# A change to a kernel

A Trainium2 kernel in raw Bass. Each change is traced through the code before it is run; then its result is given, and at the end why.

## The inputs

From the reference program:

~~~python
D_MODEL = 1024
BATCH = 1
SEQ = 512
DEPTH = 2
HEAD_DIM = 64
MLA_HEADS = 6
MLA_NOPE = 64
MLA_ROPE = 32
MLA_V = 64
MLA_Q_LORA = 256
MLA_KV_LORA = 128
NSA_HEADS = 6
NSA_KV_HEADS = 2
NSA_GROUP = NSA_HEADS // NSA_KV_HEADS
NSA_BRANCHES = 3
CMP_LEN = 32
CMP_STRIDE = 16
CMP_HIDDEN = 128
SEL_LEN = 64
SEL_TOPK = 16
WINDOW = 512
SB_HEADS = 4
D_MIX = MLA_HEADS * MLA_V + NSA_HEADS * HEAD_DIM + SB_HEADS * HEAD_DIM
D_FF = 2816
ROPE_THETA = 500000.0
PARTIAL_ROT = HEAD_DIM // 4
Q_BLOCK = 128
EPS = 1e-6
NEG_INF = -1e30
FORCE_SCORE = 1e4
NSA_KV_W = NSA_KV_HEADS * HEAD_DIM
IN_WIDTHS = (MLA_Q_LORA, MLA_KV_LORA, MLA_ROPE,
             NSA_HEADS * HEAD_DIM,
             NSA_KV_W, NSA_KV_W, NSA_KV_W, NSA_KV_W, NSA_KV_W, NSA_KV_W,
             NSA_HEADS * NSA_BRANCHES,
             SB_HEADS * HEAD_DIM, SB_HEADS * HEAD_DIM, SB_HEADS * HEAD_DIM)
D_IN = sum(IN_WIDTHS)
DEPTH_2 = 1
CHUNK = 128
GM_GROUPS = 8
GM_GROUP_DIM = 64
WINDOW_2 = 128
Q_HEADS = 8
def setup_inputs(seed=0):
    out = dict(first_inputs(seed))
    for name, value in second_inputs(seed + 1).items():
        if name != "x":
            out[name + "_2"] = value
    return out
def setup_inputs(seed=0):
    import zlib
    import numpy as np
    out = dict(_drawn_inputs(seed))
    spreads = {}
    factors = {'mla_q_norm': 5.514,
     'mla_kv_norm': 4.479,
     'nsa_gate_bias': 4.326,
     'nsa_cmp_pos_k': 8.0,
     'ffn2_norm': 2.926,
     'attn_norm_g_2': 3.288,
     'gm_v_norm_g_2': 6.896,
     'gm_b_spatial_2': 6.128,
     'attn_sinks_2': 61.112,
     'ffn_norm_g_2': 2.679,
     'router_group_b_2': 3.308,
     'router_expert_b_2': 32.913}
    for name, (base, spread) in spreads.items():
        noise = np.random.default_rng([zlib.crc32(name.encode()), seed]).standard_normal(out[name].shape)
        drawn = base * np.exp(spread * noise) if base else spread * noise
        out[name] = __import__('jax').numpy.asarray(drawn.astype(out[name].dtype))
    for name, factor in factors.items():
        out[name] = (out[name] * factor).astype(out[name].dtype)
    return out
~~~

## The kernel

This version passes the check below. Parts that the changes do not touch are left out, as marked.

~~~python
from contextlib import ExitStack
import numpy as np
import concourse.bass as bass
from concourse import mybir
ALU = mybir.AluOpType
ACT = mybir.ActivationFunctionType
AX = mybir.AxisListType
F32 = mybir.dt.float32
F32R = mybir.dt.float32r
P = 128
S = 512
D = 1024
KC = D // P
# ... lines 14 to 18 left out
FS = 256
# ... lines 20 to 25 left out
for _name, _n in (("ident", 128), ("ones", 128), ("negones", 128), ("negtri", 128), ("causal", 128),
                  ("strict", 128), ("tril", 128), ("r_mla", 96), ("r_nsa", 128), ("cos_mla", 512),
                  ("sin_mla", 512), ("cos_nsa", 512), ("sin_nsa", 512), ("cmp_mask", 4 * 31),
                  ("cmp_valid", 4), ("desc4", 4), ("desc16", 16), ("group_rows", 4 * 128),
                  ("bucket_rows", 384), ("window_row", 384), ("tok_ids", 16), ("iota", 128)):
# ... lines 31 to 102 left out
HEADS = [("mla", h) for h in range(6)] + [("nsa", h) for h in range(6)]
SB_HEADS = 4
T_LIN = len(MIX)
OUT_SEQ = [("p", 0), ("p", 1), ("p", 2), ("p", 3), ("sb", 0), ("p", 4), ("sb", 1), ("p", 5), ("p", 6), ("sb", 2),
           ("sb", 3), ("p", 7)] + [("q", c) for c in range(KC)]
OUT_T = {j: T_LIN + len(HEADS) + i for i, j in enumerate(OUT_SEQ)}
# ... lines 109 to 116 left out
LAST_TICKET = {}
for _i, _j in enumerate(MIX):
    if _j[2] is not None:
        LAST_TICKET[_j[2]] = _i
MIX_DMAS = [1, 3, 4, 3, 1, 2, 1, 1, 1, 1, 2, 2, 1, 1, 1, 1, 1, 1, 1]
W_OUT0 = 14
NLM = len(MIX_DMAS)
COMPRESS_AFTER = {("sk", 1): (1, 0, 8), ("rope", 8): (1, 8, 16), ("sv", 1): (0, 0, 8), ("rope", 11): (0, 8, 16)}
GELU_IN_AT = {("rope", 9): 1, ("rope", 0): 0}
GELU_AT = {("sv", 1): 1, ("uq", 2): 0}
# ... lines 127 to 135 stand in the diff
SB_PLACE = {0: (0, 0), 1: (1, P), 2: (2, 0), 3: (1, 0)}
UNITS = []
for _kind, _h in HEADS:
    for _i in range(TB):
# ... lines 140 to 144 left out
SWA_UNITS = [(h, i) for h in range(8) for i in range(TB)]
NX = 16
XF = 512
# ... lines 148 to 156 left out
def build(nc, a, out):
    with ExitStack() as ctx:
        def sb(name, shape):
            return ctx.enter_context(nc.sbuf_tensor(name, shape, F32))
        def sem(name):
            return ctx.enter_context(nc.semaphore(name))
        const = sb("const", [P, _CN])
        def cst(name, rows=P, lo=0, hi=None):
            c0, c1 = _CONST[name]
            return const[0:rows, c0 + lo:(c1 if hi is None else c0 + hi)]
# ... lines 167 to 173 left out
        slot = [sb(f"weights{s}", [P, 2048]) for s in range(3)]
# ... lines 175 to 177 left out
        et = sb("exp_tile", [P, 2, S])
        rt = sb("recip_tile", [P, S])
# ... lines 180 to 210 left out
        rank = sb("rank", [P, 2, TB])
# ... lines 212 to 217 left out
        eps_sq = sb("eps_sq", [P, 1])
# ... lines 219 to 259 left out
        ws_T = et[:, :, :].rearrange("p a (b c) -> p (a b) c", c=P)
# ... lines 261 to 310 left out
        out_hi = [split_at(f"out_hi{j}", [P, 1536], "arena", 3072 + 1536 * j) for j in range(2)]
        out_lo = [split_at(f"out_lo{q}", [P, 1536], "weights", 2048 * q) for q in range(3)]
        LOAD_COLS = [KC * w for w in (256, 224, 256, 256, 256, 256, 128, 256, 256, 256)]
        acc = [ctx.enter_context(nc.psum_tensor(f"acc{i}", [P, S], F32)) for i in range(2)]
        score = [ctx.enter_context(nc.psum_tensor(f"score{i}", [P, S], F32)) for i in range(4)]
        turn = [ctx.enter_context(nc.psum_tensor(f"turn{i}", [P, S], F32)) for i in range(2)]
# ... lines 317 to 328 left out
        w_loaded = [sem(f"w_loaded{s}") for s in range(3)]
        small_loaded = sem("small_loaded")
        acc_full = sem("acc_full")
        acc_free = [sem(f"acc_free{i}") for i in range(2)]
# ... lines 333 to 336 left out
        rstd_ready = sem("rstd_ready")
        h_ready = sem("h_ready")
# ... lines 339 to 444 left out
        def full_at(l, base, n):
            return at(l, TLF, base + n + 1)
# ... lines 447 to 459 left out
        w_in, w_out = dmajor("w_in"), dmajor("w_out")
# ... lines 461 to 463 left out
        x_in = arena[:, 0:4096].rearrange("p (b d) -> p b d", d=D)
# ... lines 465 to 470 left out
        def s3(s, c, n):
            return slot[s][:, 0:c * n].rearrange("p (c n) -> p c n", n=n)
        SECOND = ([("u", 0), ("u", 256), ("v", 0), ("v", 256), ("q", 0), ("q", 256), ("kv", 0)]
                  + [("gate", c) for c in range(0, 2048, 256)]
                  + [("pa", 0), ("pa", 512), ("pb", 0), ("pb", 512)]
# ... lines 476 to 484 stand in the diff
                 + [("gate", c, 7 + c // 2) for c in range(6, 16)]
                 + [("pa", c, 15 + c // 4) for c in range(8)]
                 + [("pb", c, 17 + c // 4) for c in range(8)]
                 + [("wo", c, 19 + c // 2) for c in range(8)]
                 + [("route", 0, None), ("routet", 0, None), ("rank", 0, None)])
        NT2 = len(SEC_T)
        assert NSEC % 3 == 2
        T2 = {(n, i): j for j, (n, i, _) in enumerate(SEC_T)}
        LAST2 = {ld: j for j, (_, _, ld) in enumerate(SEC_T) if ld is not None}
        SV_STEP = 12
        block = ctx.enter_context(nc.Block())
        @block.sync
        def _(sp):
            sp.dma_start(x_in, x_tok).then_inc(x_loaded, 16)
            sp.dma_start(const[:, :], a["const"]).then_inc(x_loaded, 16)
            with nc.allow_non_contiguous_dma(reason="small parameter vectors, once"):
                for i, name in enumerate(("ffn1_norm", "mix_norm", "ffn2_norm")):
# ... lines 502 to 530 left out
            def ffn(l, ph):
                def load(s, sl, ap):
                    if not isinstance(sl, int) or sl > 0 or ph == 0:
                        sp.wait_ge(w_split[s], slices_at(l, ph, sl))
                    else:
                        sp.wait_ge(acc_full, mix_full(l, W_DONE[s]))
                    sp.dma_start(s3(s, KC, FS) if s < 2 else s3(2, 2, D), ap).then_inc(w_loaded[s], 16)
# ... lines 538 to 543 left out
            def mix_loads(l):
                wi = w_in[l]
                def cols(s, c0, n, at_=0, w=256):
                    sp.dma_start(s3(s, KC, w)[:, :, at_:at_ + n], wi[:, :, c0:c0 + n]).then_inc(w_loaded[s], 16)
                for n in range(NLM):
# ... lines 549 to 551 left out
                    else:
                        if n - 3 < N_SPLIT:
                            sp.wait_ge(mix_w_split, at(l, N_SPLIT, n - 2))
                        else:
                            sp.wait_ge(acc_full, mix_full(l, LAST_TICKET[n - 3] + 1))
# ... lines 557 to 577 left out
                    elif n == 4:
                        cols(s, C_VC, 256)
                    elif n == 5:
                        cols(s, C_VS, 128)
                        cols(s, C_VW, 128, at_=128)
                    elif n == 6:
                        cols(s, C_KW, 128, w=128)
                    elif n == 7:
                        cols(s, C_SQ, 256)
                    elif n == 8:
                        cols(s, C_SK, 256)
                    elif n == 9:
                        cols(s, C_SV, 256)
                    elif n == 12:
                        sp.dma_start(s3(s, 2, 576), w_uq[l]).then_inc(w_loaded[s], 16)
                    elif n == 13:
                        sp.dma_start(s3(s, 1, 768), w_ukv[l]).then_inc(w_loaded[s], 16)
                    elif n < 12:
# ... lines 596 to 604 stand in the diff
                ffn(l, 0)
                mix_loads(l)
                ffn(l, 1)
            L = DEPTH
# ... lines 609 to 611 left out
            for n, (name, c0) in enumerate(SECOND):
# ... lines 613 to 615 left out
                else:
                    sp.wait_ge(acc_full, full_at(L, 0, LAST2[n - 3] + 1))
                if name == "q":
                    for c in range(2):
                        for g in range(2):
                            h = c0 // 128 + c + 4 * g
                            sp.dma_start(s3(s, KC, 256)[:, :, 128 * c + 64 * g:128 * c + 64 * g + 64],
                                         w_in2[:, :, 1024 + HD * h:1024 + HD * h + HD]).then_inc(w_loaded[s], 16)
                elif name in ("pa", "pb"):
                    sp.dma_start(s3(s, 4, 512), (w_pa if name == "pa" else w_pb)[:, :, c0:c0 + 512]
                                 ).then_inc(w_loaded[s], 16)
                elif name == "wo":
                    sp.dma_start(s3(s, KC, 256), w_out2[:, :, c0:c0 + 256]).then_inc(w_loaded[s], 16)
                else:
                    first = {"u": 0, "v": 512, "kv": 1536, "gate": 1792}[name]
                    sp.dma_start(s3(s, KC, 256), w_in2[:, :, first + c0:first + c0 + 256]
                                 ).then_inc(w_loaded[s], 16)
            sp.wait_ge(acc_full, full_at(L, 0, T2["wo", KC - 1] + 1))
# ... lines 634 to 677 left out
        L = DEPTH
# ... lines 679 to 700 left out
        def taken(eng, l, base, n):
            eng.wait_ge(acc_free[n % 2], free_at(l, base, n + 2))
# ... lines 703 to 723 left out
        def swa_info(n):
            h, i = SWA_UNITS[n]
            g, c = h // 4, h % 4
            lo = max(0, i - 1)
# ... lines 728 to 734 left out
        NSW = len(SWA_UNITS)
        U2 = DEPTH * NU
        @block.tensor
        def _(pe):
            mm = nc.tensor.matmul
            def acc_wait(l, base, n):
                pe.wait_ge(acc_free[n % 2], free_at(l, base, n))
                return acc[n % 2]
            def slot_wait(s, l, n_dmas):
                pe.wait_ge(w_loaded[s], at(l, 16 * SLOT_DMAS[s], 16 * n_dmas))
            def norm(k):
# ... lines 746 to 748 left out
                mm(turn[0][:, :], cst("ones"), h_T[:, KC - 1, :], start=False, stop=True).then_inc(ssq_full, 1)
            def slices(l, ph):
                base, gub = (B1, B2)[ph], ph * 2 * NSL
                def half(sl, w):
# ... lines 753 to 758 left out
                    hi, lo = [t[:, :].rearrange("p (c n) -> p c n", n=FS) for t in (w_hi[w], w_lo[w])]
                    def chunk(c, kc):
                        cols = slice(c * P, (c + 1) * P)
# ... lines 762 to 779 left out
                def down(sl, par, last):
# ... lines 781 to 783 left out
                    hi, lo = [t[:, :].rearrange("p (c n) -> p c n", n=D) for t in (w_hi[tile], w_lo[tile])]
                    for c in range(KC):
                        pe.wait_ge(acc_free[c % 2], at(l, TL // 2, base // 2 + sl * (KC // 2) + c // 2 + 1))
                        cols = slice(c * P, (c + 1) * P)
# ... lines 788 to 792 left out
                        m.then_inc(acc_full, 1)
                run_slices(pe, NSL, up, down)
            def linear(ps, s, width, col, m_cols, rhs, n_k, ready=None, chunk_ready=h_ready):
                for kc in range(n_k):
                    if ready is not None:
                        pe.wait_ge(chunk_ready, ready + kc + 1)
# ... lines 799 to 806 left out
            def linear_split(ps, n, width, col, m_cols, ready=None):
                for kc in range(KC):
                    if ready is not None:
                        pe.wait_ge(h_split, ready + kc + 1)
# ... lines 811 to 864 left out
            def mix(l):
# ... lines 866 to 879 left out
                for n, (name, i, ld, who) in enumerate(MIX):
# ... lines 881 to 885 left out
                    if (name, i) == ("kc", 0):
# ... lines 887 to 889 left out
                        mm(turn[1][:, :], cst("ones"), probs[:, 2, :], start=True, stop=True).then_inc(lssq_full, 1)
# ... lines 891 to 946 left out
                    m.then_inc(acc_full, 1)
# ... lines 948 to 961 left out
                def suffixes(h):
                    pe.wait_ge(sp_ready, at(l, SB_HEADS, h + 1))
                    for j in range(TB):
# ... lines 965 to 968 left out
                        for jj in range(j + 1, TB):
                            m = mm(ps[:, o + (jj - j) * P:o + S - j * P], cst("negones"),
# ... lines 971 to 973 left out
                def sb_values(h):
                    r = slice((h % 2) * HD, (h % 2) * HD + HD)
                    ps = acc_wait(l, BM, OUT_T["sb", h])
# ... lines 977 to 980 left out
                    m.then_inc(acc_full, 1)
                def out_first(c):
                    j = c // 2
                    if c == 0:
                        pe.wait_ge(o_split, at(l, 6, 6))
                    if c % 2 == 0:
                        pe.wait_ge(out_split, at(l, 4, j + 1))
# ... lines 988 to 1000 stand in the diff
                remaining(1)
                out_first(0)
                out_first(1)
# ... lines 1004 to 1013 left out
                out_first(5)
                suffixes(3)
                out_first(6)
# ... lines 1017 to 1023 stand in the diff
                for c in range(KC):
                    out_second(c)
            pe.sem_inc(acc_free[0], 1)
            pe.sem_inc(acc_free[1], 1)
            pe.sem_inc(acc_full, 1)
# ... lines 1029 to 1036 left out
            for c in range(KC):
                if c >= 2:
                    pe.wait_ge(x_final, c - 1)
                for b in range(TB):
                    m = nc.tensor.transpose(turn[c % 2][:, b * P:(b + 1) * P], x_in[:, b, c * P:(c + 1) * P], ident)
# ... lines 1042 to 1061 left out
            mm(turn[1][:, :], cst("ones"), o_T[:, 4, :], start=False, stop=True).then_inc(ssq_full, 2)
# ... lines 1063 to 1076 left out
            def chunk_of(ps, ld, width, col, hi, lo, kcs, n_k, ready=None, sem_=h_split):
                for kc in kcs:
                    if ready is not None:
                        pe.wait_ge(sem_, ready + kc + 1)
# ... lines 1081 to 1083 left out
            def tokens_of(ps, ld, col, n, blocks):
                for j, b in enumerate(blocks):
                    cols = slice(b * P, (b + 1) * P)
# ... lines 1087 to 1092 left out
            def linear2(n, name, i, ld, kcs=range(KC), ready=None):
                ps = acc_wait(L, 0, n) if kcs[0] == 0 else acc[n % 2]
                pe.wait_ge(sec_split, ld + 1)
                m = chunk_of(ps[:, :], ld, 256, (i % 2) * P, normed(mix_h[0]), normed(mix_h[1]), kcs, KC, ready)
                if kcs[-1] == KC - 1:
                    m.then_inc(acc_full, 1)
            def spatial(i):
# ... lines 1100 to 1110 left out
                m.then_inc(acc_full, 1)
            def sliding_and_gates():
# ... lines 1113 to 1118 left out
                def turns(n):
# ... lines 1120 to 1123 left out
                    for j in range(len(u["v"])):
                        m = nc.tensor.transpose(turn[n % 2][:, j * P:(j + 1) * P],
                                                probs[:, n % 3, j * P:(j + 1) * P], ident)
                    m.then_inc(t_full, 1)
                def values(n):
# ... lines 1129 to 1132 left out
                    pe.wait_ge(pt_ready, u0 + n + 1)
                    for j, v in enumerate(u["v"]):
                        m = mm(score[2 + t % 2][u["out"], u["blk"]], v, probs_T[:, n % 2, j * P:(j + 1) * P],
                               start=j == 0, stop=j == len(u["v"]) - 1, skip_group_check=True)
# ... lines 1137 to 1154 stand in the diff
            for n, (name, i, ld) in enumerate(SEC_T):
                if name == "sv":
                    continue
                if name == "gate":
                    if i == 0:
# ... lines 1160 to 1166 stand in the diff
                if name == "route":
                    norm(3 * L + 2)
                if name == "routet":
                    turn_h(0, 2)
                    pe.wait_ge(logit_ready, 1)
                if name == "rank":
# ... lines 1173 to 1181 left out
                elif name == "wst":
                    for g in range(4):
                        m = nc.tensor.transpose(ps[:, g * P:(g + 1) * P], ws_n[:, 4 * i + g, :], ident)
                elif name in ("pa", "pb"):
# ... lines 1186 to 1193 left out
                elif name == "route":
                    for kc in range(KC):
                        pe.wait_ge(h_ready, KC * (3 * L + 2) + kc + 1)
# ... lines 1197 to 1209 left out
                m.then_inc(acc_full, 1)
# ... lines 1211 to 1220 left out
            def gate_or_up(t, bank, n, q):
                for j in range(2):
                    pe.wait_ge(x_lo_ready[t], n * 2 + j + 1)
                    hi, lo = (w[t][j][:, :].rearrange("p (c f) -> p c f", f=XF) for w in (x_hi, x_lo))
# ... lines 1225 to 1235 left out
            def down_x(n, extra=None):
                pe.wait_ge(xhid_split, n + 1)
                pe.wait_ge(yslot_ready, n + 1)
                for j in range(2):
# ... lines 1240 to 1244 left out
                    hi, lo = (w[t][j][:, :].rearrange("p (c d) -> p c d", d=D) for w in (x_hi, x_lo))
                    for c in range(2):
                        for hf in range(2):
                            cols = slice(hf * S, (hf + 1) * S)
# ... lines 1249 to 1296 left out
        def _(act):
            fn = nc.scalar.activation
            def split_weights(l, ph, w, sl, tile=None):
                tile = w if tile is None else tile
                dmas = ph * (NSL + sum(MIX_DMAS[w::3]))
                act.wait_ge(w_loaded[w], at(l, 16 * SLOT_DMAS[w], 16 * dmas + sl * 16 + 16))
                fn(w_hi[tile][:, :], slot[w][:, :], ACT.Copy).then_inc(w_hi_ready[w], 1)
            def split_mix(l, n):
                dmas = NSL + sum(MIX_DMAS[n % 3:n + 1:3])
                act.wait_ge(w_loaded[n % 3], at(l, 16 * SLOT_DMAS[n % 3], 16 * dmas))
                if n >= 2:
                    act.wait_ge(acc_full, mix_full(l, LAST_TICKET[n - 2] + 1))
                w = LOAD_COLS[n]
                fn(mix_w[n % 2][0][:, 0:w], slot[n % 3][:, 0:w], ACT.Copy).then_inc(mix_w_hi_ready, 1)
            def split_second(n):
                s = n % 3
                act.wait_ge(w_loaded[s], 16 * (L * SLOT_DMAS[s] + sum(SEC_DMAS[s:n + 1:3])))
                if n >= 2:
                    act.wait_ge(acc_full, full_at(L, 0, LAST2[n - 2] + 1))
                fn(sec_hi[n % 2][:, :], slot[s][:, :], ACT.Copy).then_inc(sec_hi_ready, 1)
            def norm_both():
                k = 3 * L
                for c in range(KC):
                    act.wait_ge(x_final, k * KC + c + 1)
                    fn(h_T[:, c, :], x_T[:, c, :], ACT.Square)
                    act.drain()
                    fn(o_T[:, c, :], h_T[:, c, :], ACT.Copy, scale=g_both[:, 0, c:c + 1]
                       ).then_inc(squared, 1 if c < KC - 1 else KC + 1)
# ... lines 1325 to 1334 stand in the diff
                split_second(1)
            def norm(k, split=None, mix=None):
                for c in range(KC):
                    act.wait_ge(x_final, k * KC + c + 1)
# ... lines 1339 to 1344 left out
                fn(rstd[:, :], turn[0][:, :], ACT.Ln, scale=1.0 / D, bias=eps[:, :])
                act.drain()
                fn(rstd[:, :], rstd[:, :], ACT.Exp, scale=-0.5).then_inc(rstd_ready, 1)
                if split:
                    for c in range(KC):
                        act.wait_ge(h_ready, k * KC + c + 1)
                        fn(h_hi[:, c, :], h_T[:, c, :], ACT.Copy).then_inc(h_hi_ready, 1)
                if mix is not None:
                    for c in range(KC):
                        act.wait_ge(h_ready, k * KC + c + 1)
                        fn(mix_h[0][:, c, :], h_T[:, c, :], ACT.Copy).then_inc(h_hi_ready, 1)
                    split_mix(mix, 1)
            def slices(l, ph):
                gub, fb = ph * 2 * NSL, (F1, F2)[ph]
                def step(sl):
# ... lines 1360 to 1364 left out
                    if later:
                        if not isinstance(sl, int) or sl >= 2:
                            act.wait_ge(acc_full, full_at(l, fb, (sl - 1) * KC))
# ... lines 1368 to 1370 left out
                    for c in range(2):
                        fn(et[:, c, :], score[c][:, :], ACT.Exp, scale=-1.0).then_inc(sig_ready, 1)
# ... lines 1373 to 1377 left out
            def attend(l, per, u0, n_units, info, fr, fbase, head0, dest, sink):
                def exps(n):
# ... lines 1380 to 1387 left out
                    if sink:
                        m = fn(stats[:, 3, st:st + 1], sinks[:, u["h"]:u["h"] + 1], ACT.Exp,
                               bias=stats[:, 0, st:st + 1])
                    m.then_inc(exp_ready, 1)
                def evac_turn(n):
# ... lines 1393 to 1397 left out
                    fn(probs_T[0:r, n % 2, 0:w], turn[n % 2][0:r, 0:w], ACT.Copy).then_inc(pt_ready, 1)
                def head_out(n):
                    u = info(n)
                    if u["end"]:
                        t, c = head0 + u["head"], u["head"] // 2
                        act.wait_ge(pv_done, at(l, per, u0 + n + 1))
                        fn(dest[u["out"], c, :], acc[t % 2][u["out"], :], ACT.Copy
                           ).then_inc(acc_free[t % 2], 1)
# ... lines 1406 to 1417 left out
            def mix(l):
                for n, (name, i, ld, who) in enumerate(MIX):
                    if who == "act":
                        act.wait_ge(acc_full, mix_full(l, n + 1))
# ... lines 1422 to 1426 left out
                        else:
                            t, sc = EVAC[name, i]
                            m = fn(t, acc[n % 2][0:t.shape[0], 0:t.shape[1]], ACT.Copy, scale=sc)
                        m.then_inc(acc_free[n % 2], 1)
                    if ld is not None and ld + 2 < N_SPLIT and LAST_TICKET[ld] == n:
                        split_mix(l, ld + 2)
                    if (name, i) in GELU_AT:
                        act.wait_ge(gelu_pre, at(l, 2, 2 - GELU_AT[name, i]))
                        fn(cmp_t[:, 2, :], cmp_t[:, 1, :], ACT.Tanh, scale=GC).then_inc(gelu_exp, 1)
# ... lines 1436 to 1438 left out
                    if (name, i) == ("ks", 0):
                        act.wait_ge(lssq_full, l + 1)
                        fn(et[:, 0, :], turn[0][:, :], ACT.Ln, scale=1.0 / 256, bias=eps[:, :])
                        fn(et[:, 1, :], turn[1][:, :], ACT.Ln, scale=1.0 / 128, bias=eps[:, :])
                        act.drain()
                        fn(et[:, :, :], et[:, :, :], ACT.Exp, scale=-0.5).then_inc(lrstd_ready, 1)
                    if name == "gate":
                        taken(act, l, BM, n)
# ... lines 1447 to 1453 stand in the diff
                    fn(out_hi[j % 2][:, :], slot[ld % 3][:, 0:1536], ACT.Copy).then_inc(out_hi_ready, 1)
                def logs(h):
                    act.drain()
                    act.wait_ge(z_full, at(l, SB_HEADS, h + 1))
# ... lines 1458 to 1463 left out
                    fn(e, e, ACT.Exp, scale=-1.0)
                    act.drain()
                    fn(e, e, ACT.Ln, bias=1.0).then_inc(log_ready, 1)
                def shares(h):
                    act.wait_ge(suffix_full, at(l, SB_HEADS, h + 1))
                    if h >= 2:
                        act.wait_ge(acc_full, mix_full(l, OUT_T["sb", h - 2] + 1))
                    for b, n in SB_BANKS:
                        m = fn(sb_a[h % 2][:, b, 0:n], sb_bank[h % 2][b][:, 0:n], ACT.Exp)
                    m.then_inc(a_exp, 1)
                def sb_out(h):
                    t = OUT_T["sb", h]
                    act.wait_ge(acc_full, mix_full(l, t + 1))
                    r = slice((h % 2) * HD, (h % 2) * HD + HD)
                    fn(o_T[r, 6 + h // 2, :], acc[t % 2][r, :], ACT.Copy).then_inc(acc_free[t % 2], 1)
# ... lines 1479 to 1504 left out
            def gelu_tanh(j):
                act.wait_ge(gelu_pre, 2 * L + j + 1)
                fn(gelu_t[j % 2][:, :], gelu_t[j % 2][:, :], ACT.Tanh, scale=2 * GC).then_inc(gelu_exp, 1)
            def sliding_and_gates():
                u0 = L * NU
                def exps(n):
# ... lines 1511 to 1515 left out
                    fn(stats[:, 3, st:st + 1], sinks[:, u["h"]:u["h"] + 1], ACT.Exp,
                       bias=stats[:, 0, st:st + 1]).then_inc(exp_ready, 1)
                def evac_turn(n):
# ... lines 1519 to 1522 left out
                    fn(probs_T[:, n % 2, 0:w], turn[n % 2][:, 0:w], ACT.Copy).then_inc(pt_ready, 1)
# ... lines 1524 to 1530 left out
                def gate_out(g):
                    n = T2["gate", g]
                    act.wait_ge(acc_full, full_at(L, 0, n + 1))
# ... lines 1534 to 1536 left out
                    fn((sig_a if g < 8 else sig_b)[:, g % 8, :], acc[n % 2][:, :], ACT.Tanh, scale=0.5
                       ).then_inc(acc_free[n % 2], 1)
# ... lines 1539 to 1560 left out
            for n, (name, i, ld) in enumerate(SEC_T):
                if (name, i) == ("gate", 0):
                    sliding_and_gates()
                if name in ("u", "v", "q", "k", "vtok"):
                    act.wait_ge(acc_full, full_at(L, 0, n + 1))
# ... lines 1566 to 1578 left out
                    m.then_inc(acc_free[n % 2], 1)
# ... lines 1580 to 1583 left out
                if name == "k":
# ... lines 1585 to 1587 left out
                    fn(lnst[:, 3, :], lnst[:, 2, :], ACT.Exp, scale=-0.5).then_inc(ln_rstd, 1)
# ... lines 1589 to 1591 left out
                if name == "route":
                    norm(3 * L + 2)
                    act.wait_ge(acc_full, full_at(L, 0, n + 1))
                    fn(logit_T, acc[n % 2][0:20, :], ACT.Copy).then_inc(acc_free[n % 2], 1)
# ... lines 1596 to 1604 left out
            def split_x(t, n):
                for j in range(2):
                    act.wait_ge(x_loaded_w[t][j], n * 16 + 16)
                    fn(x_hi[t][j][:, :], x_raw[t][j], ACT.Copy).then_inc(x_hi_ready[t], 1)
# ... lines 1609 to 1613 left out
            def hidden_out(n):
                act.wait_ge(xhid_turned, n + 1)
                fn(xhid_hi[:, :, :], turn[0][:, :].rearrange("p (c t) -> p c t", t=P), ACT.Copy).then_inc(xhid_hi_ready, 1)
# ... lines 1617 to 1623 left out
            def step(n, q, first=False, last=None, fresh=False):
# ... lines 1625 to 1629 left out
                fn(sig, score[q][:, :], ACT.Tanh, scale=0.5).then_inc(xsig_ready, 1)
# ... lines 1631 to 1682 left out
        def _(dve):
# ... lines 1684 to 1704 left out
            def norm_split(l, ph, k):
                nth = 1 if ph is None else 2 * ph
                hi, lo = mix_h if ph is None else (h_hi, h_lo)
# ... lines 1708 to 1724 left out
            def slices(l, ph, k):
                base, gub = (F1, F2)[ph], ph * 2 * NSL
                def gate(sl):
# ... lines 1728 to 1745 left out
                def down(sl, last=False, chunks=range(KC)):
                    for c in chunks:
                        dve.wait_ge(acc_full, full_at(l, base, sl * KC + c + 1))
                        V.scalar_tensor_tensor(x_T[:, c, :], acc[c % 2][:, :], 0.5, x_T[:, c, :],
                                               ALU.mult, ALU.add).then_inc(acc_free[c % 2], 1)
# ... lines 1751 to 1836 left out
            def mix(l):
# ... lines 1838 to 1850 left out
                for n, (name, i, ld, who) in enumerate(MIX):
                    ps = acc[n % 2]
                    if who == "dve":
                        dve.drain()
                        dve.wait_ge(acc_full, mix_full(l, n + 1))
                    if name == "gate":
                        V.tensor_tensor(gates[:, :, :], ps[:, 0:72].rearrange("p (b g) -> p b g", g=18),
                                        gbias[:, bass.ds(l, 1), :].broadcast_to([P, TB, 18]), ALU.add
                                        ).then_inc(acc_free[n % 2], 1)
# ... lines 1860 to 1872 left out
                    elif name == "rope":
                        t, kind, _ = ROPES[i]
                        r = t.shape[0]
                        V.tensor_tensor(rt[0:r, :], ps[0:r, :], cst("sin_" + kind, rows=r), ALU.mult
                                        ).then_inc(acc_free[n % 2], 1)
# ... lines 1878 to 1890 left out
                        else:
                            V.tensor_tensor(t, t, rt[0:r, :], ALU.add).then_inc(rope_ready, 1)
# ... lines 1893 to 1916 left out
                             ).then_inc(a_ready, 1)
                def add_out(part, c):
                    t = OUT_T[part, c]
                    dve.wait_ge(acc_full, mix_full(l, t + 1))
# ... lines 1921 to 1927 stand in the diff
                add_out("p", 0)
                split_out(1)
                add_out("p", 1)
                softplus(1)
# ... lines 1932 to 1961 left out
            def route(n, ps):
                V.tensor_tensor(lg[:, :, :], ps[:, 0:80].rearrange("p (b g) -> p b g", g=20),
                                rb[:, :].unsqueeze(1).broadcast_to([P, TB, 20]), ALU.add
                                ).then_inc(acc_free[n % 2], 1)
# ... lines 1966 to 2005 left out
            for c in range(KC):
                dve.wait_ge(xt_full, c + 1)
                V.tensor_copy(x_T[:, c, :], turn[c % 2][:, :]).then_inc(x_final, 1)
# ... lines 2009 to 2013 left out
            V.tensor_tensor(rrow, turn[1][0:8, 0:384], cst("window_row", rows=8), ALU.add).then_inc(relrow_ready, 1)
# ... lines 2015 to 2023 left out
                norm_split(l, 1, l * 3 + 2)
                slices(l, 1, l * 3 + 3)
            def split_second(n):
# ... lines 2027 to 2032 stand in the diff
                    dve.wait_ge(h_hi_ready, 3 * KC * L + c + 1)
                    V.tensor_tensor(mix_h[1][:, c, :], h_T[:, c, :], mix_h[0][:, c, :], ALU.subtract).then_inc(h_split, 1)
                dve.wait_ge(squared, 3 * L * KC + KC)
                for c in range(5, KC):
                    dve.drain()
# ... lines 2038 to 2047 stand in the diff
                split_second(1)
                for c in range(KC):
                    V.scalar_tensor_tensor(x_T[:, c, :], x_T[:, c, :], gains[:, 3 * L, c:c + 1],
                                           rstd[:, :], ALU.mult, ALU.mult).then_inc(h_ready, 1)
# ... lines 2052 to 2095 left out
            def sliding_and_gates():
# ... lines 2097 to 2123 left out
                for n in range(NSW):
# ... lines 2125 to 2130 left out
                    if n == SV_STEP:
                        for i in range(4):
                            t = T2["sv", i]
                            dve.wait_ge(acc_full, full_at(L, 0, t + 1))
                            V.tensor_tensor(ab_T[:, i, :], acc[t % 2][:, :], u_T[:, i, :], ALU.mult
                                            ).then_inc(acc_free[t % 2], 1)
                            dve.drain().then_inc(ab_ready, 1)
                    if n == SV_STEP + 1:
# ... lines 2139 to 2142 left out
                split_second(7 + NSW // 4 + 1)
                for c in range(4, 8):
                    ab_low(c)
            def gelu_at(j):
                taken(dve, L, 0, T2["u", j] if j < 4 else T2["v", 2 + (j - 4) // 2])
# ... lines 2148 to 2151 left out
                      ("q", 1): (6,), ("q", 2): (7,)}
            for n, (name, i, ld) in enumerate(SEC_T):
                ps = acc[n % 2]
                if (name, i) == ("gate", 0):
# ... lines 2156 to 2168 stand in the diff
                    dve.drain()
                    V.scalar_tensor_tensor(gv, sig_b[:, i, :], 1.0, ps[:, :], ALU.add, ALU.mult
                                           ).then_inc(acc_free[n % 2], 1)
                    dve.drain()
# ... lines 2173 to 2181 left out
                if ld is not None and name != "gate" and LAST2[ld] == n and ld + 2 < NSEC:
                    split_second(ld + 2)
                if (name, i) == ("pb", 7):
                    merged_low(7)
                if name == "wo":
                    V.scalar_tensor_tensor(x_T[:, i, :], ps[:, :], 0.5, x_T[:, i, :], ALU.mult, ALU.add
                                           ).then_inc(acc_free[n % 2], 1)
# ... lines 2189 to 2194 left out
                elif name == "rank":
# ... lines 2196 to 2199 left out
                    m.then_inc(acc_free[n % 2], 1)
# ... lines 2201 to 2217 left out
            def slot_numbers(ps_):
# ... lines 2219 to 2225 left out
                V.tensor_scalar(rank[:, :, :], rank[:, :, :], -float(P), None, ALU.add)
            def split_x(t, n, chunks=(0, 1)):
                for j in chunks:
                    dve.wait_ge(x_hi_ready[t], n * 2 + j + 1)
                    V.tensor_tensor(x_lo[t][j][:, :], x_raw[t][j], x_hi[t][j][:, :], ALU.subtract
                                    ).then_inc(x_lo_ready[t], 1)
            def mine_split(n, q):
                for t in range(2):
                    dve.wait_ge(mine_hi_ready, n * 2 + t + 1)
                    m = V.tensor_tensor(mine_lo[q][:, 4 * t:4 * t + 4, :], turn[t][:, :].rearrange("p (c t) -> p c t", t=P),
                                        mine_hi[q][:, 4 * t:4 * t + 4, :], ALU.subtract)
                m.then_inc(mine_ready, 1)
            def hidden_split(n):
                dve.wait_ge(xhid_hi_ready, n + 1)
                V.tensor_tensor(xhid_lo[:, :, :], turn[0][:, :].rearrange("p (c t) -> p c t", t=P), xhid_hi[:, :, :],
                                ALU.subtract).then_inc(xhid_split, 1)
            def step(n, q, first=False, last=None):
# ... lines 2243 to 2250 stand in the diff
                dve.wait_ge(x_used["u"], n * 2 + 4)
                V.scalar_tensor_tensor(xhid, xhid, 0.5, score[2 + q][:, :], ALU.mult, ALU.mult).then_inc(xhid_ready, 1)
                if last is None:
                    split_x("u", n + 1)
# ... lines 2255 to 2260 left out
            split_x("g", 0, (0,))
            slot_numbers(0)
            split_x("g", 0, (1,))
            split_x("u", 0)
# ... lines 2265 to 2305 left out
        def _(pool):
            pool.sem_inc(ids_free, 1)
            pool.wait_ge(relrow_ready, 1)
            pool.dma_start(rel_dram, rrow.unsqueeze(1).broadcast_to([8, P, 384])).then_inc(rel_stored, 16)
            pool.wait_ge(rel_stored, 16)
            pool.wait_ge(acc_full, full_at(L, 0, T2["u", 1] + 1))
# ... lines 2312 to 2368 left out
~~~

## The check

Each version is built for the chip and then run in the instruction-level simulator with its race detector on. The run must end, and the outputs must be finite and agree with the reference within bounds. A version can fail by a data race, a semaphore race, a deadlock, NaN or inf, wrong values, a read of memory that it has not written, or a refusal by the build. The simulator fills memory that was never written with NaN and refuses most reads of bytes that still belong to an earlier tile.

## Change 1, to the kernel above

~~~diff
--- before.py
+++ after.py
@@ -127,9 +127,10 @@
 GELU_OUT_AT = {("rope", 12): 1, ("rope", 2): 0}
 LAST_TICKET[10] = TICKET["xs_k", 0]
 LAST_TICKET[11] = TICKET["rope", 12]
-for _n in range(W_OUT0, W_OUT0 + 4):
-    LAST_TICKET[_n] = OUT_T["p", 2 * (_n - W_OUT0) + 1]
-LAST_TICKET[W_OUT0 + 4] = OUT_T["q", KC - 1]
+P_LOAD, Q_LOAD = (14, 15, 16, 18), 17
+for _j, _n in enumerate(P_LOAD):
+    LAST_TICKET[_n] = OUT_T["p", 2 * _j + 1]
+LAST_TICKET[Q_LOAD] = OUT_T["q", KC - 1]
 N_ROPE = 13
 W_DONE = {n % 3: LAST_TICKET[n] + 1 for n in range(NLM - 3, NLM)}
 SLOT_DMAS = [2 * NSL + sum(MIX_DMAS[s::3]) for s in range(3)]
@@ -476,9 +477,9 @@
                   + [("wo", c) for c in range(0, 1024, 256)])
         SEC_DMAS = [4 if n == "q" else 1 for n, _ in SECOND]
         NSEC = len(SECOND)
-        SEC_T = ([("u", c, c // 2) for c in range(4)]
+        SEC_T = ([("wst", b, None) for b in range(2)]
+                 + [("u", c, c // 2) for c in range(4)]
                  + [("v", b, 2 + b // 2) for b in range(4)]
-                 + [("wst", b, None) for b in range(2)]
                  + [("q", c, 4 + c // 2) for c in range(4)] + [("k", 0, 6), ("vtok", 0, 6)]
                  + [("gate", c, 7 + c // 2) for c in range(6)]
                  + [("sv", c, None) for c in range(4)]
@@ -596,9 +597,9 @@
                         w1 = a["nsa_cmp_w1_k" if n == 11 else "nsa_cmp_w1_v"][l].rearrange("(c q d) j -> q d c j", q=2, d=HD)
                         for q in range(2):
                             sp.dma_start(s3(s, 16, P)[q * HD:(q + 1) * HD], w1[q]).then_inc(w_loaded[s], 16)
-                    elif n < W_OUT0 + 4:
-                        sp.dma_start(s3(s, 6, 256), w_out[l][:, 0:6, (n - W_OUT0) * 256:(n - W_OUT0 + 1) * 256]
-                                     ).then_inc(w_loaded[s], 16)
+                    elif n != Q_LOAD:
+                        j = P_LOAD.index(n)
+                        sp.dma_start(s3(s, 6, 256), w_out[l][:, 0:6, j * 256:(j + 1) * 256]).then_inc(w_loaded[s], 16)
                     else:
                         sp.dma_start(s3(s, 2, D), w_out[l][:, 6:8, :]).then_inc(w_loaded[s], 16)
             with sp.Fori(0, DEPTH) as l:
@@ -988,13 +989,13 @@
                     ps = acc_wait(l, BM, OUT_T["p", c])
                     for kc in range(6):
                         cols = slice(kc * 256 + (c % 2) * P, kc * 256 + (c % 2) * P + P)
-                        hi, lo = out_hi[j % 2][:, cols], out_lo[(W_OUT0 + j) % 3][:, cols]
+                        hi, lo = out_hi[j % 2][:, cols], out_lo[P_LOAD[j] % 3][:, cols]
                         mm(ps[:, :], hi, o_hi[:, kc, :], start=kc == 0, stop=False)
                         mm(ps[:, :], hi, o_lo[:, kc, :], start=False, stop=False)
                         m = mm(ps[:, :], lo, o_hi[:, kc, :], start=False, stop=kc == 5)
                     m.then_inc(acc_full, 1)
                 def out_second(c):
-                    ld = W_OUT0 + 4
+                    ld = Q_LOAD
                     ps = acc_wait(l, BM, OUT_T["q", c])
                     linear(ps, ld % 3, D, c * P, P, o_T[:, 6:8, :], 2).then_inc(acc_full, 1)
                 remaining(0)
@@ -1017,7 +1018,7 @@
                 sb_values(2)
                 sb_values(3)
                 out_first(7)
-                ld = W_OUT0 + 4
+                ld = Q_LOAD
                 slot_wait(ld % 3, l, NSL + sum(MIX_DMAS[ld % 3:ld + 1:3]))
                 taken(pe, l, BM, OUT_T["sb", 2])
                 taken(pe, l, BM, OUT_T["sb", 3])
@@ -1137,18 +1138,22 @@
                     m.then_inc(pv_done, 1)
                 taken(pe, L, 0, T2["vtok", 0])
                 taken(pe, L, 0, T2["k", 0])
+                def half_gate(m):
+                    g = m // 2
+                    linear2(T2["gate", g], "gate", g, 7 + g // 2, range(4 * (m % 2), 4 * (m % 2) + 4))
                 scores(0)
                 scores(1)
+                half_gate(0)
                 scores(2)
                 for n in range(NSW):
                     if n + 3 < NSW:
                         scores(n + 3)
                     turns(n)
-                    if n == SV_STEP:
+                    if n + 1 == SV_STEP:
                         for i in range(4):
                             spatial(i)
-                    g = n // 2
-                    linear2(T2["gate", g], "gate", g, 7 + g // 2, range(4 * (n % 2), 4 * (n % 2) + 4))
+                    if n + 1 < NSW:
+                        half_gate(n + 1)
                     if n >= 1:
                         values(n - 1)
                 values(NSW - 1)
@@ -1160,7 +1165,7 @@
                         sliding_and_gates()
                     continue
                 if name in ("u", "q", "k"):
-                    linear2(n, name, i, ld, ready=3 * KC * L if n == 0 else None)
+                    linear2(n, name, i, ld, ready=3 * KC * L if (name, i) == ("u", 0) else None)
                     continue
                 if (name, i) == ("wst", 0):
                     pe.wait_ge(ws_loaded, 32)
@@ -1325,10 +1330,10 @@
                 split_second(0)
                 act.wait_ge(ssq_full, k + 2)
                 fn(rstd[:, :], turn[0][:, :], ACT.Ln, scale=1.0 / D, bias=eps[:, :])
-                fn(et[:, 0, :], turn[1][:, :], ACT.Ln, scale=1.0 / D, bias=eps_sq[:, :])
+                fn(rt[:, :], turn[1][:, :], ACT.Ln, scale=1.0 / D, bias=eps_sq[:, :])
                 act.drain()
                 fn(rstd[:, :], rstd[:, :], ACT.Exp, scale=-0.5)
-                fn(et[:, 0, :], et[:, 0, :], ACT.Exp, scale=-0.5).then_inc(rstd_ready, 2)
+                fn(rt[:, :], rt[:, :], ACT.Exp, scale=-0.5).then_inc(rstd_ready, 2)
                 for c in range(KC):
                     act.wait_ge(h_ready, k * KC + c + 1)
                     fn(mix_h[0][:, c, :], h_T[:, c, :], ACT.Copy).then_inc(h_hi_ready, 1)
@@ -1447,7 +1452,7 @@
                         fn(gates_e[:, :, :], gates[:, :, :], ACT.Exp, scale=-1.0).then_inc(gate_exp, 1)
                 attend(l, NU, 0, NU, unit_info, l, BM, T_LIN, o_T, False)
                 def split_out(j):
-                    ld = W_OUT0 + j
+                    ld = P_LOAD[j]
                     act.wait_ge(w_loaded[ld % 3], at(l, 16 * SLOT_DMAS[ld % 3], 16 * (NSL + sum(MIX_DMAS[ld % 3:ld + 1:3]))))
                     if j >= 2:
                         act.wait_ge(acc_full, mix_full(l, OUT_T["p", 2 * j - 3] + 1))
@@ -1921,7 +1926,7 @@
                     V.tensor_tensor(x_T[:, c, :], acc[t % 2][:, :], x_T[:, c, :], ALU.add).then_inc(acc_free[t % 2], 1)
                 def split_out(j):
                     dve.wait_ge(out_hi_ready, at(l, 4, j + 1))
-                    V.tensor_tensor(out_lo[(W_OUT0 + j) % 3][:, :], slot[(W_OUT0 + j) % 3][:, 0:1536], out_hi[j % 2][:, :],
+                    V.tensor_tensor(out_lo[P_LOAD[j] % 3][:, :], slot[P_LOAD[j] % 3][:, 0:1536], out_hi[j % 2][:, :],
                                     ALU.subtract).then_inc(out_split, 1)
                 split_out(0)
                 softplus(0)
@@ -2027,6 +2032,12 @@
                 dve.wait_ge(sec_hi_ready, n + 1)
                 V.tensor_tensor(sec_lo[n % 3][:, :], slot[n % 3][:, :], sec_hi[n % 2][:, :], ALU.subtract
                                 ).then_inc(sec_split, 1)
+            def turned_weights(i):
+                n = T2["wst", i]
+                dve.wait_ge(acc_full, full_at(L, 0, n + 1))
+                V.tensor_tensor(ws_T[:, 4 * i:4 * i + 4, :], acc[n % 2][:, :].rearrange("p (g t) -> p g t", t=P),
+                                cst("tril").unsqueeze(1).broadcast_to([P, 4, P]), ALU.mult
+                                ).then_inc(acc_free[n % 2], 1)
             def norm_both():
                 def low(c):
                     dve.drain()
@@ -2038,10 +2049,12 @@
                     m = V.tensor_tensor(o_T[:, 4, :], o_T[:, 4, :], o_T[:, c, :], ALU.add)
                 m.then_inc(summed, 1)
                 split_second(0)
+                for i in range(2):
+                    turned_weights(i)
                 dve.wait_ge(rstd_ready, 3 * L + 2)
                 for c in range(KC):
                     V.scalar_tensor_tensor(h_T[:, c, :], x_T[:, c, :], g_both[:, 1, c:c + 1],
-                                           et[:, 0, :], ALU.mult, ALU.mult).then_inc(h_ready, 1)
+                                           rt[:, :], ALU.mult, ALU.mult).then_inc(h_ready, 1)
                     if c >= 1:
                         low(c - 1)
                 low(KC - 1)
@@ -2156,13 +2169,9 @@
                     sliding_and_gates()
                     taken(dve, L, 0, T2["gate", 14])
                     taken(dve, L, 0, T2["gate", 15])
-                if name in ("wst", "pa", "pb", "wo", "routet", "rank"):
+                if name in ("pa", "pb", "wo", "routet", "rank"):
                     dve.wait_ge(acc_full, full_at(L, 0, n + 1))
-                if name == "wst":
-                    V.tensor_tensor(ws_T[:, 4 * i:4 * i + 4, :], ps[:, :].rearrange("p (g t) -> p g t", t=P),
-                                    cst("tril").unsqueeze(1).broadcast_to([P, 4, P]), ALU.mult
-                                    ).then_inc(acc_free[n % 2], 1)
-                elif name == "pa":
+                if name == "pa":
                     V.scalar_tensor_tensor(sig_a[:, i, :], sig_a[:, i, :], 1.0, ps[:, :], ALU.add, ALU.mult
                                            ).then_inc(acc_free[n % 2], 1)
                 elif name == "pb":
@@ -2243,8 +2252,9 @@
                 if not first:
                     hidden_split(n - 1)
                 if last is None:
-                    split_x("g", n + 1)
+                    split_x("g", n + 1, (0,))
                     mine_split(n + 1, 1 - q)
+                    split_x("g", n + 1, (1,))
                 dve.wait_ge(xsig_ready, n + 1)
                 V.scalar_tensor_tensor(xhid, sig, 1.0, score[q][:, :], ALU.add, ALU.mult)
                 dve.drain()
~~~

### Trace

1. Hunks in order.
   - a) `P_LOAD = (14, 15, 16, 18)`, `Q_LOAD = 17`: alters `LAST_TICKET` and `W_DONE`.
   - b) `SEC_T`: the `wst` pair moves to the front.
   - c) SP: load 17 is now the q matrix, 18 the fourth p block.
   - d) PE `out_first`, `out_second`, `slot_wait`: slots and `out_lo` index.
   - e) PE sliding loop: `half_gate` is issued one unit earlier, `spatial` at n = 11.
   - f) PE `ready` keyed on `("u", 0)`.
   - g) ACT `norm_both`: second rstd goes to `rt`, not `et[:, 0, :]`.
   - h) ACT and DVE `split_out` index.
   - i) DVE `turned_weights` inside `norm_both`, old `wst` branch removed, `rt` read.
   - j) DVE `step`: `split_x("g")` chunk 1 goes after `mine_split`.

2. Loads. Slots are 14→2, 15→0, 16→1, 17→2, 18→0. Both `MIX_DMAS[17]` and `[18]` are 1, so `SLOT_DMAS` and all counts hold. Load 17 waits for `LAST_TICKET[14]` = p1, the last reader of slot 2. Load 18 waits for `LAST_TICKET[15]` = p3, the last reader of slot 0. The SP issues 17 before 18, and neither wait needs anything later than p3. PE needs 18 for p6 and 17 only after p7, so there is no cycle here.

3. Does `out_lo` lose data? Indices are j=0→2, 1→0, 2→1, 3→0. The j=3 write now falls on the j=1 tile, which p2 and p3 read. ACT `split_out(3)` waits `OUT_T["p", 2 * j - 3] + 1`, which is p3, and DVE `split_out(3)` waits `out_hi_ready` of that very copy. p3 is complete, so both `out_hi[1]` and `out_lo[0]` are free. Slot 0 is then read by ACT and DVE, and p6 waits on `out_split`. Closed.

4. The next FFN's loads. `W_DONE` becomes {1: p5+1, 2: q7+1, 0: p7+1}. Slot 0 may be refilled after p7, while q0 to q7 run. The q matmuls read slot 2 (`ld % 3` = 2) and `o_T[:, 6:8]`. A `w_hi[0]` copy may start earlier than before. Its possible aliases `out_hi` and `out_lo` are read last by p7, which the slot 0 load has waited for. Every sb value matmul precedes p7 in `OUT_SEQ`. Slot 2 is held until q7. On each `w_loaded` semaphore the next load is issued only after the previous load has been used, so no wait can be met by two loads.

5. Tickets of the second part. Old: u 0-3, v 4-7, wst 8-9, q 10-13. New: wst 0-1, u 2-5, v 6-9, q 10-13. Shifts are even, so every acc bank parity stays. `T2` and `LAST2` are derived. `wst` has ld None and triggers no split. Pool's wait on `T2["u", 1] + 1` becomes ticket 3+1 and still names the same event.

6. Does the early `wst` block anything? PE: the ssq matmuls, `.then_inc(ssq_full, 2)`, then wst 0 and 1, then u 0. DVE: `summed`, `split_second(0)`, then `turned_weights(0)`, `(1)`, then the `rstd_ready` wait. ssq needs `summed`, which is already signalled. wst 0 needs `acc_free` at the base value, as u 0 did. u 0 at n = 2 needs `acc_free[0]` from `turned_weights(0)`, given before `h_ready`. ACT's rstd work needs ssq, not wst. No cycle on printed lines. `ws_loaded >= 32` comes from DMAs whose issue point is left out. Pool has left-out lines behind its u 1 wait, so where the loads sit relative to that wait stays open.

7. Key of `ready`. `linear2` at ("u", 0) is n = 2, and an untouched `n == 0` would have dropped the `h_split` waits. The new test keeps `3 * KC * L`. Closed.

8. `ws_T` is a view of all of `et`. It is now written before the rstd use, which was the hazard on `et[:, 0, :]`. Both the Ln and the Exp, and the DVE operand, moved to `rt`. Nothing printed in `norm_both` still names `et`. Earlier `et` traffic includes ACT writes signalled by `sig_ready` or `lrstd_ready` and read by DVE, before `x_final`. Earlier `rt` users on DVE precede `summed`, which ACT reaches through `ssq_full`. ACT's `drain` separates Ln from Exp, and `rstd_ready` +2 covers the DVE read. The PE reads `ws_T` in `spatial`, far behind acc tickets 0 and 1 being freed. Use of `et` between u and v in left-out lines cannot be judged.

9. Operands of `turned_weights`: one PSUM input, one SBUF constant, fp32 out to SBUF, as in the old branch. The Trainium skill's PSUM page allows one PSUM tensor input to VectorE. PE transposes write the acc bank and increment `acc_full` before DVE reads. Legal and ordered.

10. Sliding loop by hand, NSW = 32. Prologue: scores 0, 1, half 0, scores 2. n=0: scores 3, turns 0, half 1. n=1: half 2 (gate 1), values 0. n=11: scores 14, turns 11, spatial 0-3, half 12 (gate 6), values 10. n=30: half 31. n=31: none. All 32 halves run once, and sv tickets still lie between gates 5 and 6. `half_gate(0)` needs the freed k ticket, already required by `taken`, and `sec_split` of load 7, triggered at q 3.

11. Can the PE stall for ever in `spatial` at n = 11? spatial 1 needs `gate_out(5)`, and gate 5 finished at PE n = 10. spatial 2 needs DVE to free sv 0 at DVE n = 12. The PE has then issued scores to 14, turns to 11 and values to 9, where it had 15, 12 and 10 before. The DVE's unit 12 needs scores 12 at least. A look-ahead of two units also fits, whereas three would not. ACT's `gate_out(5)` is safe if it does not follow `evac_turn(12)`. The order of those calls is left out, so this is an exposure and not a finding.

12. Gate weights. The last split of the sliding loop is `split_second(7 + NSW // 4 + 1)` = 16, which fits one split per four units: load 9 at DVE n = 4, needed by half 8 at PE n = 7. Its ACT wait is for gate 1, complete at PE n = 2. There is slack of about three units.

13. DVE `step`. Chunk 0, then mine, then chunk 1. `x_lo_ready["g"]` still rises in the order chunk 0, chunk 1, matching the PE wait `n * 2 + j + 1`. `mine_split` waits ACT's `mine_hi_ready`, which rests on PE transposes of raw tokens. A cycle would need those transposes to come after gate chunk 1 of the same step, yet gates use the transposed tokens. `hidden_split` still comes before `mine_split` on turn[0]. Closed on dependencies.

14. Weighing. No printed line gives a fault. The riskiest new access is the early write of `ws_T` over `et`, closed by the `rt` operands in `norm_both`; then the third reuse of `out_lo[0]`, closed by the p3 wait. What remains is a possible deadlock: at PE n = 11, or through `ws_loaded` sitting behind Pool's u 1 wait. The forecast is a pass.

Verdict before the run: it passes the check (chance of passing: 71 in 100).

### Result

The version passed the check. It also gave the right result on a Trainium2 chip.

## Why change 1 passed

A near version deadlocked:

~~~text
DeadlockException: Deadlock detected!
simulate(): machine quiescent with 6 timeline(s) still parked — deadlock:
  Core 0: PE waits for ACT, ACT waits for PE.
  The program has branches, so an instruction said to be still to come may never run.
  Core 0: PE is stuck at I-5196 (EventSemaphore, just before kernel.py:1075): acc_free0 (Sem107) is 274 and must be >= 276. ACT I-8539 (Activation, kernel.py:1542) would add 1, but comes 11 instructions after I-8520, where ACT is stuck; 20 more instructions would add to it.
[cut]
~~~

From that version to this one:

~~~diff
--- before.py
+++ after.py
@@ -1150,5 +1150,5 @@
                         scores(n + 3)
                     turns(n)
-                    if n == SV_STEP:
+                    if n + 1 == SV_STEP:
                         for i in range(4):
                             spatial(i)
~~~

The PE accumulator tickets form a fixed order that issue order must follow. In `SEC_T`, counted by hand, `wst` takes 0-1, u 2-5, v 6-9, q 10-13, k and vtok 14-15, gates 0-5 16-21, sv 22-25, and gate 6 is 26. `acc_wait` makes ticket 26 wait until ticket 24, sv 2, has been freed.

`half_gate` now runs one unit ahead, so gate 6 starts with `half_gate(12)` at n = 11. The line `if n + 1 == SV_STEP` issues all four `spatial(i)` just before it.

In the near version `if n == SV_STEP` left them to n = 12. PE then waited at gate 6 for sv tickets whose matmuls stood later in its own queue. The message shows `acc_free0` at 274 where 276 is needed. The missing two are likely sv 0 and sv 2, which DVE frees at its own `n == SV_STEP`. The ACT instruction named is only a later incrementer, likely a `gate_out`; ACT in turn waits for PE.

The deciding rule comes from the code: an in-order PE stream must issue tickets in ticket order. The message confirms the stall but does not name the sv pair. The chip run of the passing version gave the right result; the near version on a chip was not run.

The trace in hindsight. The forecast was right. Step 10 decided it: "spatial 0-3, half 12 (gate 6)" at n = 11, with the sv tickets between gates 5 and 6. Step 11 tested the new place of `spatial`, but left it open and never said that ticket 26 stalls if sv comes later. Step 14 ranked the `ws_T` write above this order.

One false step: 14 says "the third reuse of `out_lo[0]`". The indices are 2, 0, 1, 0, so j = 1 and j = 3 write it: one reuse per layer.

The pass settles, for these runs, the doubts on `ws_loaded` behind Pool's wait (step 6), `et` use in unseen lines (8) and the ACT call order (11). Those steps, and the split at DVE n = 4 in step 12, rested on left-out lines.

To carry over. When a software-pipelined matmul moves earlier on an in-order engine that shares ticketed accumulator banks, check that every lower ticket is still issued before it, and keep any special-step block that issues a lower ticket ahead of it, here by moving it the same distance.
